# A change to a kernel

A Trainium2 kernel in raw Bass. Each change is traced through the code before it is run; then its result is given, and at the end why.

## The inputs

From the reference program:

~~~python
D_MODEL = 2048
BATCH = 1
SEQ = 256
DEPTH = 1
MIX_WIDTH = D_MODEL
ATTN_WIDTH = MIX_WIDTH // 2
REC_WIDTH = MIX_WIDTH - ATTN_WIDTH
N_ATTN_HEADS = 8
V_HEAD_DIM = ATTN_WIDTH // N_ATTN_HEADS
QK_NOPE_DIM = 128
QK_ROPE_DIM = 64
QK_HEAD_DIM = QK_NOPE_DIM + QK_ROPE_DIM
Q_LORA_RANK = 512
KV_LORA_RANK = 256
ROPE_THETA = 10000.0
Q_BLOCK = 128
N_REC_HEADS = 8
REC_HEAD_DIM = REC_WIDTH // N_REC_HEADS
CONV_WIDTH = 4
LRU_C = 8.0
N_PEER_HEADS = 8
PEER_TOPK = 16
N_KEYS = 128
N_EXPERTS = N_KEYS * N_KEYS
PEER_QUERY_DIM = 256
PEER_HALF = PEER_QUERY_DIM // 2
TOKEN_CHUNK = 128
EPS = 1e-6
OFF_CQ = 0
OFF_CKV = OFF_CQ + Q_LORA_RANK
OFF_KR = OFF_CKV + KV_LORA_RANK
OFF_XR = OFF_KR + QK_ROPE_DIM
OFF_YG = OFF_XR + REC_WIDTH
IN_COLS = OFF_YG + REC_WIDTH
DEPTH_2 = 2
GRID_W = 64
CTX_LEN = 256
D_MLSTM = D_MODEL // 2
N_MLSTM_HEADS = 4
MLSTM_HEAD_DIM = D_MLSTM // N_MLSTM_HEADS
MLSTM_CHUNK = 64
QK_CONV = 3
N_DIR = 2
D_POOL = D_MODEL - D_MLSTM
D_SGU = D_MODEL
def setup_inputs(seed=0):
    out = dict(first_inputs(seed))
    for name, value in second_inputs(seed + 1).items():
        if name != "x":
            out[name + "_2"] = value
    return out
def setup_inputs(seed=0):
    import zlib
    import numpy as np
    out = dict(_drawn_inputs(seed))
    spreads = {}
    factors = {'b_rgate': 4.877,
     'b_igate': 2.826,
     'ffn_norm_g': 7.313,
     'ctx_2': 8.0,
     'c_ctx_2': 6.251,
     'ada_b_2': 5.298,
     'conv_qk_2': 54.424,
     'b_igate_2': 64.0,
     'b_fgate_2': 3.56,
     'mh_norm_g_2': 8.0,
     'pool_scale_2': 8.0,
     'sgu_ln_g_2': 8.0,
     'sgu_ln_b_2': 45.24,
     'b_sp_2': 7.182}
    for name, (base, spread) in spreads.items():
        noise = np.random.default_rng([zlib.crc32(name.encode()), seed]).standard_normal(out[name].shape)
        drawn = base * np.exp(spread * noise) if base else spread * noise
        out[name] = __import__('jax').numpy.asarray(drawn.astype(out[name].dtype))
    for name, factor in factors.items():
        out[name] = (out[name] * factor).astype(out[name].dtype)
    return out
~~~

## The kernel

This version passes the check below. Parts that the changes do not touch are left out, as marked.

~~~python
from contextlib import ExitStack
import numpy as np
import concourse.bass as bass
from concourse import mybir
F32 = mybir.dt.float32
F32R = mybir.dt.float32r
I32 = mybir.dt.int32
U32 = mybir.dt.uint32
ALU = mybir.AluOpType
ACT = mybir.ActivationFunctionType
AX = mybir.AxisListType
P = 128
D = 2048
S = 256
TT = S // P
KD = D // P
# ... lines 17 to 29 left out
NEG = -1.0e30
RING = 4
PIECES = 4
BANKS = 8
# ... lines 34 to 41 stand in the diff
    return n % FIRST_PLACES if n < FIRST_ROWS else (n - FIRST_ROWS + FIRST_PLACES) % ROWS
ADA_ORDER = tuple(range(24))
# ... lines 44 to 55 stand in the diff
COLS = {}
_at = 0
for _name, _n in (("mix_g", 16), ("q_g", 4), ("kv_g", 2), ("attn_g", 8), ("rec_g", 8), ("conv_w", 32),
                  ("conv_b", 8), ("b_rg", 8), ("b_ig", 8), ("lam", 8), ("conv_qk", 48), ("ada_b", 96),
# ... lines 60 to 70 left out
class Plan:
# ... lines 72 to 76 left out
    def units(self, name, n):
        for i in range(n):
            self.unit[name, i] = len(self.unit)
# ... lines 80 to 91 left out
    def ada_slot(self, c, s):
        name = ("ada", c)
# ... lines 94 to 102 left out
    def split_chunk(self, name, c, units, ada=None):
        for i in range(units):
            self.unit[name, c * units + i] = len(self.unit)
        eng = "pool" if name in LO_POOL else "dve"
        for j in range(8):
            self.piece[name, c, j] = len(self.piece)
            self.lo[eng] += 1
            self.piece_lo.append((eng, self.lo[eng]))
            if j % 2:
                self.slot[name, c, j // 2] = len(self.loads)
                self.loads.append((name, c, j // 2, 2048))
                self.release.append(("lo_" + eng, self.lo[eng]))
                if ada is not None:
                    self.ada_slot(ada, j // 2)
# ... lines 117 to 124 left out
    def turn(self, c):
        self.unit["adaT", c] = len(self.unit)
    def ada(self, chunks):
        for n, c in enumerate(chunks):
            self.gemm(("ada", c), 1, 4, 1, 2048)
            if n:
                self.unit["adaT", chunks[n - 1]] = len(self.unit)
        if chunks:
            self.unit["adaT", chunks[-1]] = len(self.unit)
# ... lines 134 to 137 left out
def make_plan():
    p = Plan()
    p.ada(ADA_START)
# ... lines 141 to 151 left out
    for step in range(2 * NH + 2):
# ... lines 153 to 155 left out
        if step in ADA_ATT:
            p.ada((ADA_ATT[step],))
    p.units("rec_ss", 1)
    p.units("attT", 4)
    p.gemm("w_out", 4, 4, 2, 2048)
    p.ada(ADA_OUT)
    p.units("fT", 8)
# ... lines 163 to 172 stand in the diff
        name, c = step
        if name == "l_g":
            p.gemm("l_g", 1, 1, 1, 256)
        else:
            p.split_chunk(name, c, 2, LAT_ADA.get(step))
        if LAT_ADAS[at] is not None:
            p.turn(LAT_ADAS[at])
        if step == ("l_u", 0):
# ... lines 181 to 188 left out
        if step == ("l_zp", 1):
            p.units("rT", 4)
            p.units("yp", 4)
        if step == ("l_z", 0):
# ... lines 193 to 198 left out
    p.ada(ADA_POST)
# ... lines 200 to 206 left out
def build(nc, t, out):
    plan = make_plan()
    ctx = ExitStack()
    with ctx:
# ... lines 211 to 213 left out
        def sem(name):
            if name not in sems:
                sems[name] = ctx.enter_context(nc.semaphore(name))
            return sems[name]
# ... lines 218 to 220 left out
        X = sb("X", TT * D)
        HT = sb("HT", KD * S)
# ... lines 223 to 237 left out
        ada = sb("ada", 2 * 48 * 2)
# ... lines 239 to 255 left out
        IDENT = const("ident")
# ... lines 257 to 260 left out
        x3 = X[:, :].rearrange("p (t n) -> p t n", t=TT)
        xn3 = XN[:, :].rearrange("p (t n) -> p t n", t=TT)
        ht = HT[:, :].rearrange("p (k s) -> p k s", k=KD)
# ... lines 264 to 289 left out
        QT = HT[:, 0:2048].rearrange("p (h s) -> p h s", h=NH)
        KT = HT[:, 2048:4096].rearrange("p (h s) -> p h s", h=NH)
# ... lines 292 to 307 left out
        cand3 = CAND.rearrange("p (h c) -> p h c", h=2)
        HOT = w(11264, 1024)
        EARLY_ROWS = nc.alloc_sbuf_tensor_at("early_rows", [P, PIECES * 2048], F32,
                                             offset=ring_base + 4 * RING * 2048).ap()
# ... lines 312 to 317 stand in the diff
            past = seen.setdefault(row_slot(n), [])
            slot_before.append(past[-1] if past else None)
            past.append(n)
            slot_turn.append(len(past))
        def row_place(n):
# ... lines 323 to 329 stand in the diff
        KC2 = w(16392, 2048).rearrange("p (j s) -> p j s", j=8)
        VC = w(18440, 2056).rearrange("p (t h n) -> p t h n", t=TT, h=MH)
        LIF = w(20496, 1024).rearrange("p (g s) -> p g s", g=2)
        QL2 = w(4096, 2048).rearrange("p (j s) -> p j s", j=8)
# ... lines 334 to 361 left out
        ada_v = ada[:, :].rearrange("p (l k c) -> p l k c", l=2, k=48)
# ... lines 363 to 365 left out
        def bank(key):
            b = plan.unit[key] % BANKS
            return psum[:, 512 * b:512 * b + 512]
        def wait_unit(eng, key):
            u = plan.unit[key]
            eng.wait_ge(sem(f"bank_full{u % BANKS}"), u // BANKS + 1)
        def give(ins, key):
            u = plan.unit[key]
            ins.then_inc(sem(f"bank_free{u % BANKS}"), 1)
        def gave(eng, key):
            u = plan.unit[key]
            eng.wait_ge(sem(f"bank_free{u % BANKS}"), u // BANKS + 1)
        def chain(eng, name):
            count = [0]
            def seq(ins):
                count[0] += 1
                ins.then_inc(sem(name), 1)
                eng.wait_ge(sem(name), count[0])
# ... lines 384 to 386 left out
        def _(sp):
            sp.dma_start(x3, t["x"].rearrange("(t p) n -> p t n", p=P)).then_inc(sem("x_loaded"), 16)
            for n, (name, c, s, width) in enumerate(plan.loads):
                if n >= RING:
                    kind, value = plan.release[n - RING]
                    if kind == "used":
                        sp.wait_ge(sem("slot_used"), value)
                    elif kind in ("lo_dve", "lo_pool"):
                        sp.wait_ge(sem(kind), value)
                    else:
                        sp.wait_ge(sem(f"bank_full{value % BANKS}"), value // BANKS + 1)
# ... lines 398 to 403 left out
            for n in range(2 * TT):
                tt, a = n // 2, slice(D // 2 * (n % 2), D // 2 * (n % 2) + D // 2)
                sp.wait_ge(sem("y_done"), n + 1)
                sp.dma_start(out[tt * P:(tt + 1) * P, a], x3[:, tt, a]).then_inc(sem("stored"), 16)
            sp.wait_ge(sem("stored"), 2 * 16 * TT)
        @block.gpsimd
        def _(pool):
            nc.gpsimd.memset(cond_s[:, 32:64], 0.0).then_inc(sem("cond_zero"), 1)
            nc.gpsimd.memset(XR[:, :, 0:3], 0.0).then_inc(sem("padded"), 1)
            for n, (table, tt, j) in enumerate(ROW_LIST):
                if table == "u" and j % 32 == 0:
# ... lines 415 to 423 left out
                row, full, _ = row_place(n)
# ... lines 425 to 428 left out
                ).then_inc(full, 16)
# ... lines 430 to 451 left out
        def _(pe):
            def open_unit(key):
                u = plan.unit[key]
                if u >= BANKS:
                    pe.wait_ge(sem(f"bank_free{u % BANKS}"), u // BANKS)
                return bank(key)
            def close(ins, key):
                ins.then_inc(sem(f"bank_full{plan.unit[key] % BANKS}"), 1)
# ... lines 460 to 463 left out
            def token_gemm(name, chunks, lhs, slots=4, kps=4, width=512):
                for c in range(chunks):
                    o = [open_unit((name, 2 * c + tt)) for tt in range(TT)]
                    for s in range(slots):
                        sl = slot_of(name, c, s)
# ... lines 469 to 478 left out
            def feature_gemm(name, chunks, rhs):
                for c in range(chunks):
                    o = [open_unit((name, 4 * c + m4)) for m4 in range(4)]
                    for s in range(4):
                        sl = slot_of(name, c, s)
# ... lines 484 to 492 left out
            def split_chunk(name, c, hi, lo, features, later=None, ada=None):
                o = [open_unit((name, 2 * c + i)) for i in range(2)]
                for j in range(8):
                    n = plan.piece[name, c, j]
                    eng, count = plan.piece_lo[n]
                    pe.wait_ge(sem("lo_" + eng), count)
# ... lines 499 to 525 left out
            def ada_slot(c, s):
# ... lines 527 to 530 left out
                sl = slot_of(name, 0, s)
# ... lines 532 to 548 left out
            def ada_group(chunks):
                for n, c in enumerate(chunks):
                    ada_chunk(c)
                    if n:
                        ada_turn(chunks[n - 1])
                if chunks:
                    ada_turn(chunks[-1])
            def gate_gemm(name, rhs):
                sl = slot_of(name, 0, 0)
# ... lines 558 to 574 left out
            def transposes(name, tiles, src, first=0):
                for i in range(first, tiles // 2):
                    o = open_unit((name, i))
                    for kk in range(2):
                        for tt in range(TT):
                            m = nc.tensor.transpose(o[:, kk * S + tt * P:kk * S + (tt + 1) * P],
                                                    src(2 * i + kk, tt), IDENT)
                    close(m, (name, i))
# ... lines 583 to 590 left out
            ada_group(ADA_START)
# ... lines 592 to 606 left out
            for j in range(8):
                o = open_unit(("gates", j))
                for g in range(2):
                    m = nc.tensor.matmul(o[:, g * S:g * S + S], WG[:, g, j, :], xc3[:, j, :], start=True, stop=True)
                close(m, ("gates", j))
            pe.wait_ge(sem("qk_ready"), TT)
            for h in range(NH):
                for i, (n, qs, ks) in enumerate(((DN, lambda tt: qr4[:, tt, h, 0:DN], lambda tt: kv4[:, tt, h, 0:DN]),
                                                 (DR, lambda tt: qr4[:, tt, h, DN:DQ], lambda tt: kr4[:, tt, h, :]))):
                    o = open_unit(("qkT", 2 * h + i))
                    for a, src in enumerate((qs, ks)):
                        for tt in range(TT):
                            m = nc.tensor.transpose(o[0:n, a * S + tt * P:a * S + (tt + 1) * P], src(tt), IDENT)
                    close(m, ("qkT", 2 * h + i))
            pe.wait_ge(sem("qkT_act"), NH)
            pe.wait_ge(sem("qkT_dve"), NH)
            for step in range(2 * NH + 2):
                i = step
                if i < 2 * NH:
                    h, tt = i // 2, i % 2
                    nk = P * (tt + 1)
                    o = open_unit(("score", i))
# ... lines 629 to 631 left out
                    close(m, ("score", i))
                i = step - 1
                if 0 <= i < 2 * NH:
                    pe.wait_ge(sem("prob_ready"), i + 1)
                    o = open_unit(("probT", i))
                    for kt in range(i % 2 + 1):
                        m = nc.tensor.transpose(o[:, kt * P:(kt + 1) * P], PR[:, i % 2, kt * P:(kt + 1) * P], IDENT)
                    close(m, ("probT", i))
                i = step - 2
                if 0 <= i < 2 * NH:
                    pe.wait_ge(sem("probT_ready"), i + 1)
                    o = open_unit(("pv", i))
# ... lines 644 to 646 left out
                    close(m, ("pv", i))
                if step in ADA_ATT:
                    ada_group((ADA_ATT[step],))
            pe.wait_ge(sem("rec_sq"), 1)
            o = open_unit(("rec_ss", 0))
# ... lines 652 to 654 left out
            close(m, ("rec_ss", 0))
# ... lines 656 to 659 left out
            ada_group(ADA_OUT)
# ... lines 661 to 664 left out
            for c in range(4):
                feature_gemm(("pq", c), 1, ht)
                pe.wait_ge(sem("pq_ready"), 4 * c + 4)
                for tt in range(TT):
                    o = open_unit((("psc", c), tt))
                    for a in range(4):
                        k = 4 * c + a
# ... lines 672 to 682 stand in the diff
            wait_split("x2T")
            def latent_chunk(name, c):
                if name == "l_g":
                    split_gates("l_g", LO_EVEN)
                else:
                    split_chunk(name, c, HI, LO_EVEN, name in ("l_q", "l_k"), ada=LAT_ADA.get((name, c)))
                before = LAT_ADAS[LAT.index((name, c))]
                if before is not None:
                    ada_turn(before)
            def m_scores(h):
                for n in (2 * h, 2 * h + 1):
                    r = 4 * (n % 2) + h
                    o = open_unit(("mb", n))
                    m = nc.tensor.matmul(o[:, 0:S], IDENT[0:8, r:r + 1].to_broadcast([8, P]),
                                         GROWS[0:8, 2 + r // 4, 0:S], start=True, stop=True)
                    close(m, ("mb", n))
                for i, kk in enumerate((KC2, KL2)):
                    o = open_unit(("ms", 2 * h + i))
# ... lines 701 to 704 left out
                    close(m, ("ms", 2 * h + i))
            def m_head(h):
                for d in range(2):
                    pe.wait_ge(sem("prob2_ready"), 2 * h + d + 1)
                    for tt in range(TT):
                        key = ("mn", 4 * h + 2 * d + tt)
                        o = open_unit(key)
                        tiles = [0, 1] + ([2, 3] if (tt == 1) == (d == 0) else [2 + tt])
                        for n, kt in enumerate(tiles):
# ... lines 714 to 716 left out
                        close(m, key)
            def gate_rows(name, layer):
                for i in range(4):
                    o = open_unit((name, i))
                    for a in range(4):
                        k = 32 + 4 * i + a
                        m = nc.tensor.matmul(o[:, a * P:(a + 1) * P],
                                             ada_v[:, layer, k, 0:1].to_broadcast([P, P]), IDENT,
                                             start=True, stop=True)
                    close(m, (name, i))
# ... lines 727 to 730 left out
            o = open_unit(("gT", 0))
            for d in range(2):
                for kt in range(4):
                    at = 16 * kt + 8 * d
                    nc.tensor.transpose(o[:, at:at + 8], LIF[0:8, d, kt * P:(kt + 1) * P], IDENT[0:8, 0:8])
                for tt in range(TT):
                    at = 64 + 16 * tt + 8 * d
                    m = nc.tensor.transpose(o[:, at:at + 8], GROWS[0:8, d, tt * P:(tt + 1) * P], IDENT[0:8, 0:8])
            close(m, ("gT", 0))
# ... lines 740 to 748 left out
            latent_chunk("l_zp", 1)
            pe.wait_ge(sem("poolc_loaded"), 16)
            pe.wait_ge(sem("up_ready"), 1)
            for i in range(4):
                o = open_unit(("rT", i))
# ... lines 754 to 758 left out
                close(m, ("rT", i))
            pe.wait_ge(sem("poolw_loaded"), 16)
            pe.wait_ge(sem("rT_ready"), 4)
            for i in range(4):
                tt, pair = i // 2, i % 2
                o = open_unit(("yp", i))
# ... lines 765 to 769 left out
                close(m, ("yp", i))
            latent_chunk("l_z", 0)
            pe.wait_ge(sem("yp_ready"), 1)
            transposes("yT", 8, y_src)
# ... lines 774 to 780 stand in the diff
                split_chunk("w_even", c, HI_Y, LO_Y, False, later="yT" if c == 0 else None)
            ada_group(ADA_POST)
            pe.wait_ge(sem("x3_ready"), 2 * TT)
            transposes("x3T", KD, lambda k, tt: x3[:, tt, k * P:(k + 1) * P])
# ... lines 785 to 788 left out
            for i in range(8):
                tt, pair = i // 4, i % 4
                o = open_unit(("sp", i))
# ... lines 792 to 795 left out
                close(m, ("sp", i))
# ... lines 797 to 803 left out
        def _(act):
            seq = chain(act, "act_done")
            A = nc.scalar.activation
            def evac_T(name, dst, scale=None, bias=None):
                for i in range(0, 8, 2):
                    wait_unit(act, (name, i))
                    src = bank((name, i))
                    for kk in range(2):
                        k = 2 * i + kk
                        kw = {}
                        if scale is not None:
                            kw["scale"] = scale(k)
# ... lines 816 to 823 left out
            def split_T(name, scale=None, bias=None, hi=HI, whole=WHOLE, units=range(0, 8, 2)):
                for i in units:
# ... lines 826 to 830 left out
                    for kk in range(2):
                        k = 2 * i + kk
                        kw = {}
                        if scale is not None:
                            kw["scale"] = scale(k)
# ... lines 836 to 842 left out
                    A(hi[:, 2 * i:2 * i + 2, :], tmp.rearrange("p (a s) -> p a s", a=2), ACT.Copy)\
                        .then_inc(sem(name + "_act"), 1)
            def split_hi(name, c, first=0, last=8):
                for j in range(first, last):
# ... lines 847 to 850 left out
                    if n >= PIECES:
                        kind, value = plan.piece_release[n - PIECES]
                        if kind == "piece":
                            act.wait_ge(sem("piece_used"), value)
                        else:
                            act.wait_ge(sem(f"bank_full{value % BANKS}"), value // BANKS + 1)
                    at = 2048 * (slot % RING) + 1024 * (j % 2)
                    A(split[:, 2048 * (n % PIECES):2048 * (n % PIECES) + 1024], ring[:, at:at + 1024], ACT.Copy)\
# ... lines 859 to 864 left out
            def ada_rows(c):
                key = (("ada", c), 0)
                wait_unit(act, key)
                n = ADA_ORDER.index(c)
                if n:
                    wait_unit(act, ("adaT", ADA_ORDER[n - 1]))
                m = A(ADAROW, bank(key), ACT.Copy)
# ... lines 872 to 874 left out
            def ada_columns(c):
                key = ("adaT", c)
                wait_unit(act, key)
                l, at = c // N_ADA, 4 * (c % N_ADA)
                for a in range(4):
                    m = A(ada_v[:, l, at + a, :], bank(key)[:, 2 * a:2 * a + 2], ACT.Identity,
                          bias=column("ada_b", 48 * l + at + a))
                    if a < 3:
                        m.then_inc(sem("ada_tiles"), 1)
                give(m, key)
            def ada_group(chunks):
                for n, c in enumerate(chunks):
                    ada_rows(c)
                    if n:
                        ada_columns(chunks[n - 1])
                if chunks:
                    ada_columns(chunks[-1])
# ... lines 892 to 895 left out
            for tt in range(TT):
                A(w(2072 + 2048 * tt, 2048), x3[:, tt, :], ACT.Square, accum_out=st(tt)).then_inc(sem("xss_ready"), 1)
# ... lines 898 to 912 left out
            for i in range(6):
                wait_unit(act, ("uq", i))
                m = A(QR[:, i % 2, 512 * (i // 2):512 * (i // 2) + 512], bank(("uq", i)), ACT.Copy)
                give(m, ("uq", i))
            for i in range(8):
                wait_unit(act, ("ukv", i))
                m = A(KV[:, i % 2, 512 * (i // 2):512 * (i // 2) + 512], bank(("ukv", i)), ACT.Copy)
                give(m, ("ukv", i))
            for i in range(8):
                wait_unit(act, ("in_y", i))
                m = A(YG[:, S * i:S * i + S], bank(("in_y", i))[:, 0:S], ACT.Gelu)
# ... lines 924 to 932 left out
            seq(A(st(20, 8), st(20, 8), ACT.Exp, scale=-1.0))
            A(st(20, 8), st(20, 8), ACT.Ln, bias=1.0).then_inc(sem("softplus_ln"), 1)
            act.wait_ge(sem("decay_rate"), 1)
            for j in range(8):
                seq(A(GA[:, S * j:S * j + S], RR[:, S * j:S * j + S], ACT.Exp, scale=st(28 + j)))
            for j in range(8):
                m = A(RR[:, S * j:S * j + S], RR[:, S * j:S * j + S], ACT.Tanh, scale=st(36 + j))
                m.then_inc(sem("tanh_ready"), 1)
            for h in range(NH):
                wait_unit(act, ("qkT", 2 * h))
                src = bank(("qkT", 2 * h))
                seq(A(QT[:, h, :], src[:, 0:S], ACT.Copy))
                m = A(KT[:, h, :], src[:, S:2 * S], ACT.Copy)
# ... lines 946 to 957 left out
            def prob_T(i):
                nk = P * (i % 2 + 1)
                wait_unit(act, ("probT", i))
                m = A(PT[:, i % 2, 0:nk], bank(("probT", i))[:, 0:nk], ACT.Copy)
# ... lines 962 to 964 left out
            def att_out(i):
                act.wait_ge(sem("recip_ready"), i + 1)
                wait_unit(act, ("pv", i))
                m = A(AO[:, i % 2, (i // 2) * P:(i // 2 + 1) * P], bank(("pv", i))[:, 0:P], ACT.Copy, scale=st(80 + i))
                give(m, ("pv", i))
            for step in range(2 * NH + 2):
# ... lines 971 to 973 left out
                if step in ADA_ATT:
                    ada_group((ADA_ATT[step],))
# ... lines 976 to 981 left out
            act.dma_start(x3, t["x"].rearrange("(t p) n -> p t n", p=P)).then_inc(sem("x_loaded"), 16)
# ... lines 983 to 985 left out
            ada_group(ADA_OUT)
            for tt in range(TT):
                act.wait_ge(sem("x1_ready"), 7 + tt)
                A(w(6144 + 2048 * tt, 2048), x3[:, tt, :], ACT.Square, accum_out=st(8 + tt)).then_inc(sem("fss_ready"), 1)
            evac_T("fT", ht)
            for c in range(4):
                for i in range(4):
                    key = (("pq", c), i)
                    wait_unit(act, key)
                    m = A(PQ[:, 4 * c + i, :], bank(key)[:, 0:S], ACT.Copy)
# ... lines 996 to 998 left out
                for tt in range(TT):
                    key = (("psc", c), tt)
                    wait_unit(act, key)
                    m = A(SS[:, tt, 4 * c:4 * c + 4, :], bank(key), ACT.Copy)
                    give(m, key)
                    gave(act, key)
                    act.sem_inc(sem("psc_ready"), 1)
            wait_unit(act, (("pq", 3), 3))
            act.dma_start(HT[:, :], t["ctxT"]).then_inc(sem("ctx_loaded"), 16)
            def gate_exp(tt):
# ... lines 1009 to 1016 stand in the diff
            for k in range(KD):
                m = A(ht[:, k, :], ht[:, k, :], ACT.Identity, scale=ada_v[:, 0, 16 + k, 1:2], bias=ada_v[:, 0, k, 1:2])
                m.then_inc(sem("ctx_ready"), 1)
# ... lines 1020 to 1027 left out
            def value_evac(name, dst):
                for i in range(4):
                    c, tt = i // 2, i % 2
                    wait_unit(act, (name, i))
                    m = A(dst[:, tt, 2 * c:2 * c + 2, 0:MD], bank((name, i)).rearrange("p (a s) -> p a s", a=2), ACT.Copy)
# ... lines 1033 to 1044 stand in the diff
            def ln_squares(n, x, junk):
                act.wait_ge(sem("ln_mean"), n)
                for tt in range(TT):
                    if tt:
# ... lines 1049 to 1051 left out
            def value_chunk(c):
                for i in (2 * c, 2 * c + 1):
                    wait_unit(act, ("l_v", i))
                    m = A(VL[:, i % 2, 2 * c:2 * c + 2, 0:MD], bank(("l_v", i)).rearrange("p (a s) -> p a s", a=2),
                          ACT.Copy)
                    give(m, ("l_v", i))
                    gave(act, ("l_v", i))
# ... lines 1059 to 1070 left out
            def gate_rows_l(c):
                gate_evac("l_g", S)
                seq(A(GROWS[0:8, 0, :], LIF[0:8, 1, :], ACT.Abs))
                seq(A(GROWS[0:8, 0, :], GROWS[0:8, 0, :], ACT.Exp, scale=-1.0))
# ... lines 1075 to 1082 left out
            def z_chunk(c):
                for i in (2 * c, 2 * c + 1):
                    wait_unit(act, ("l_z", i))
                    if i == 0:
                        act.wait_ge(sem("og_used"), 1)
                    m = A(ZT[c][:, i % 2, :], bank(("l_z", i)), ACT.Silu)
                    give(m, ("l_z", i))
                    gave(act, ("l_z", i))
                act.sem_inc(sem("zt_ready"), 1)
            def latent_hi(name, c, evac=None):
                at = LAT.index((name, c))
                turned = LAT_ADAS[at - 1] if at else None
                if name == "l_g":
                    slot = plan.slot["l_g", 0, 0]
                    act.wait_ge(sem(f"slot_full{slot % RING}"), 16 * (slot // RING + 1))
                    A(GATE_W[:, 0:256], ring[:, 2048 * (slot % RING):2048 * (slot % RING) + 256], ACT.Copy)\
# ... lines 1099 to 1101 left out
                if turned is not None:
                    ada_columns(turned)
                if evac is not None:
                    evac(LAT[at - 1][1])
                if LAT_ADAS[at] is not None:
# ... lines 1107 to 1118 stand in the diff
            latent_hi("l_v", 0)
            gate_rows_l(0)
            conv_silu(KL2, 24)
            latent_hi("l_v", 1, value_chunk)
            latent_hi("l_u", 0, value_chunk)
            act.wait_ge(sem("guard_sum"), 1)
            A(GROWS[0:8, 0:2, 0:S], GROWS[0:8, 0:2, S:2 * S], ACT.Exp, scale=-1.0).then_inc(sem("rows_ready"), 1)
            latent_hi("l_u", 1, l_u)
            dec_exps(0)
            l_u(1)
            latent_hi("l_o", 0)
            dec_exps(1)
            l_o(0)
            latent_hi("l_o", 1)
            dec_exps(2)
            l_o(1)
            latent_hi("l_zp", 0)
# ... lines 1136 to 1141 left out
            l_zp(0)
            latent_hi("l_zp", 1)
            l_zp(1)
            for i in range(4):
                wait_unit(act, ("rT", i))
                m = A(RT[:, 2 * i:2 * i + 2, :], bank(("rT", i)), ACT.Copy)
                give(m, ("rT", i))
                gave(act, ("rT", i))
                act.sem_inc(sem("rT_ready"), 1)
            latent_hi("l_z", 0)
            latent_hi("l_z", 1, z_chunk)
            split_T("yT", hi=HI_Y, whole=WHOLE_Y, units=(0, 2))
            z_chunk(1)
            act.dma_start(LNG, t["ln_g0"].to_broadcast([P, D])).then_inc(sem("ln_loaded"), 16)
            act.dma_start(LNB, t["ln_b0"].to_broadcast([P, D])).then_inc(sem("ln_loaded"), 16)
            split_T("yT", hi=HI_Y, whole=WHOLE_Y, units=(4, 6))
            split_hi("w_even", 0)
            for i in range(4):
                wait_unit(act, ("gb0", i))
                m = A(GBC[:, 512 * i:512 * i + 512], bank(("gb0", i)), ACT.Copy)
# ... lines 1162 to 1166 left out
            ln_squares(1, x3, w(12328, 2048))
            ada_group(ADA_POST)
            for c in (20, 21) + ADA_POST:
                gave(act, ("adaT", c))
# ... lines 1171 to 1175 left out
            split_T("x3T", scale=lambda k: ada_v[:, 1, 16 + k, 0:1], bias=lambda k: ada_v[:, 1, k, 0:1])
            def odd_evac(c):
                dst, f = ((V3, ACT.Copy), (U3, ACT.Copy), (Z3, ACT.Silu))[c // 4]
# ... lines 1179 to 1203 left out
            for i in range(4):
                wait_unit(act, ("gb1", i))
                m = A(GBC1[:, 512 * i:512 * i + 512], bank(("gb1", i)), ACT.Copy)
# ... lines 1207 to 1211 left out
            ln_squares(3, x3, XN[:, 2048:4096])
        @block.vector
        def _(dve):
            seq = chain(dve, "dve_done")
            V = nc.vector
            TS, STT, TT_ = V.tensor_scalar, V.scalar_tensor_tensor, V.tensor_tensor
            def rstd(dst, src, n, eps):
# ... lines 1219 to 1224 left out
                for step in range(3):
                    seq(TT_(t_, y, y, ALU.mult))
                    seq(TT_(t_, t_, v, ALU.mult))
                    seq(STT(y if step < 2 else dst, t_, 1.5, y, ALU.add, ALU.mult))
            def evac_T(name, dst, scale=None, bias=None):
                for i in range(1, 8, 2):
                    wait_unit(dve, (name, i))
                    src = bank((name, i))
                    for kk in range(2):
                        k = 2 * i + kk
                        part = src[:, kk * S:kk * S + S]
                        if bias is not None:
                            m = TS(dst[:, k, :], part, scale(k), bias(k), ALU.mult, ALU.add)
                        elif scale is not None:
                            m = TS(dst[:, k, :], part, scale(k), None, ALU.mult)
                        else:
                            m = V.tensor_copy(dst[:, k, :], part)
# ... lines 1242 to 1246 left out
            def split_T(name, lo, scale=None, bias=None, hi=HI, whole=WHOLE, units=range(1, 8, 2)):
                for i in units:
# ... lines 1249 to 1251 left out
                    for kk in range(2):
                        k = 2 * i + kk
                        part, o = src[:, kk * S:kk * S + S], tmp[:, kk * S:kk * S + S]
# ... lines 1255 to 1457 left out
            for i in range(8):
                wait_unit(dve, ("w_out", i))
                dst = x3[:, i % 2, 512 * (i // 2):512 * (i // 2) + 512]
# ... lines 1461 to 1465 left out
            for tt in range(TT):
                dve.wait_ge(sem("fss_ready"), tt + 1)
                rstd(st(15), st(8 + tt), D, EPS)
                STT(xn3[:, tt, :], x3[:, tt, :], st(15), GF, ALU.mult, ALU.mult).then_inc(sem("fn_ready"), 1)
# ... lines 1470 to 1476 left out
            def top16(rows):
                first = [post(V.max(v[:, 0:8], data)) for v, idx, data in rows]
                done = []
                for (v, idx, data), n in zip(rows, first):
# ... lines 1481 to 1484 left out
                first = []
                for (v, idx, data), n in zip(rows, done):
                    dve.wait_ge(sem("top_done"), n)
                    first.append(post(V.max(v[:, 8:16], data)))
                for (v, idx, data), n in zip(rows, first):
# ... lines 1490 to 1492 left out
            def topk(c, tt):
# ... lines 1494 to 1502 left out
                pg = PGATE[:, tt * P + 32 * c:tt * P + 32 * c + 32]
# ... lines 1504 to 1518 left out
                post(STT(EIDX[:, tt * P + 32 * c:tt * P + 32 * c + 32], PICK[:, 0:32], float(NKEY), PICK[:, 32:64],
# ... lines 1520 to 1524 left out
            def gates(tt):
                pg = PGATE[:, tt * P:(tt + 1) * P].rearrange("p (h n) -> p h n", h=PH)
# ... lines 1527 to 1530 left out
            def dots(tt, first, last):
                for j in range(first, last):
                    row, full, value = row_place(ROW_AT["u", tt, j])
                    dve.wait_ge(full, value)
                    c = tt * P + j
                    V.tensor_tensor_reduce(out=row, in0=row, in1=xn3[:, tt, :], scale=1.0,
                                           scalar=0.0, op0=ALU.mult, op1=ALU.add, accum_out=PACT[:, c:c + 1])\
                        .then_inc(sem("row_used"), 1)
            def dots_done(n):
                dve.wait_ge(sem("row_used"), n)
                dve.sem_inc(sem("dots_ready"), 1)
            def conv_unit(name, i, dst, c0, per=1):
# ... lines 1543 to 1547 left out
                seq(STT(y[:, 1:S], x_[:, 0:S - 1], column("conv_qk", c0 + i), y[:, 1:S], ALU.mult, ALU.add))
                m = STT(y[:, 0:S - 1], x_[:, 1:S], column("conv_qk", 32 + c0 + i), y[:, 0:S - 1], ALU.mult, ALU.add)
                if half == per - 1:
                    give(m, key)
                    gave(dve, key)
# ... lines 1553 to 1558 stand in the diff
            dots(0, 4, 10)
            topk(2, 0)
            dots(0, 10, 16)
            topk(3, 0)
            dots(0, 16, 22)
            gates(0)
# ... lines 1565 to 1591 stand in the diff
                split_lo(name, c, 0, 3)
                for args in units[0:2]:
                    conv_unit(*args)
                split_lo(name, c, 3, 5)
# ... lines 1596 to 1598 left out
            split_lo("l_q", 0)
            lo_and_conv("l_q", 1, [("l_q", i, QL2, 0, 2) for i in range(4)])
            lo_and_conv("l_k", 0, [("l_q", i, QL2, 0, 2) for i in range(4, 8)])
            lo_and_conv("l_k", 1, [("l_k", i, KL2, 8, 2) for i in range(4)])
# ... lines 1603 to 1606 left out
            lo_and_conv("l_v", 0, [("l_k", i, KL2, 8, 2) for i in range(4, 8)])
            split_lo("l_v", 1)
# ... lines 1609 to 1616 left out
            seq(STT(lf, lf, 0.0, GROWS[0:8, 1, :], ALU.min, ALU.subtract))
            g0, g1, g2, g3 = (GROWS[0:8, i, :] for i in range(4))
            zero8 = const("zeros")[0:8, 0:1].to_broadcast([8, S])
            for g, rev in ((g0, False), (g1, True)):
                first = 0.0
                for part in range(2):
                    a = slice(S * part, S * part + S)
# ... lines 1624 to 1626 left out
                    seq(V.tensor_tensor_scan(o, d0, zero8, first, ALU.add, ALU.add))
                    first = g[:, S * part:S * part + 1] if rev else g[:, S * part + S - 1:S * part + S]
            seq(TT_(lf, li, g1, ALU.subtract))
            seq(TT_(li, li, g0, ALU.subtract))
            for g, src, rev in ((g2, li, False), (g3, lf, True)):
                first = 0.0
                for part in range(2):
                    a = slice(S * part, S * part + S)
# ... lines 1635 to 1637 left out
                    seq(V.tensor_tensor_scan(o, d0, zero8, first, ALU.max, ALU.add))
                    first = g[:, S * part:S * part + 1] if rev else g[:, S * part + S - 1:S * part + S]
# ... lines 1640 to 1678 left out
            def weights(n):
                h, d = n // 2, n % 2
                dve.wait_ge(sem("decay_exp"), n + 1)
                for i in range(2):
                    wait_unit(dve, ("ms", 2 * h + i))
                    m = STT(DEC[d][:, 2 * i:2 * i + 2, :], bank(("ms", 2 * h + i)).rearrange("p (a s) -> p a s", a=2),
# ... lines 1685 to 1758 left out
            def post(name, gb, g, b, junks, centred, ready, gb_ready):
# ... lines 1760 to 1773 left out
                for tt in range(TT):
                    STT(junks[tt], x3[:, tt, :], st(280 + tt), g, ALU.add, ALU.mult).then_inc(sem("ln_centred"), 1)
# ... lines 1776 to 1836 left out
    after = np.where(p[:, None] >= p[None, :], 0.0, NEG)
# ... lines 1838 to 1914 left out
~~~

## The check

Each version is built for the chip and then run in the instruction-level simulator with its race detector on. The run must end, and the outputs must be finite and agree with the reference within bounds. A version can fail by a data race, a semaphore race, a deadlock, NaN or inf, wrong values, a read of memory that it has not written, or a refusal by the build. The simulator fills memory that was never written with NaN and refuses most reads of bytes that still belong to an earlier tile.

## Change 1, to the kernel above

~~~diff
--- before.py
+++ after.py
@@ -34,8 +34,9 @@
 ROWS = 10
 N_ADA = 3 * D // 512
 ROW_LIST = [("u", 0, j) for j in range(P)]
-ROW_LIST += [("u", 1, _j) for _j in range(P)]
-ROW_LIST += [("v", _tt, _j) for _tt in range(TT) for _j in range(P)]
+for _j in range(P):
+    ROW_LIST += [("v", 0, _j), ("u", 1, _j)]
+ROW_LIST += [("v", 1, _j) for _j in range(P)]
 ROW_AT = {row: n for n, row in enumerate(ROW_LIST)}
 FIRST_ROWS, FIRST_PLACES = 18, 6
 def row_slot(n):
@@ -44,12 +45,12 @@
 ADA_START = (0,)
 ADA_ATT = {2 * n - 1: n for n in range(1, 9)}
 ADA_OUT = (9, 10)
-ADA_PEER = (11, 12, 13, 14)
 ADA_POST = (22, 23)
 LAT = (("l_q", 0), ("l_q", 1), ("l_k", 0), ("l_k", 1), ("l_g", 0), ("l_v", 0), ("l_v", 1), ("l_u", 0), ("l_u", 1),
        ("l_o", 0), ("l_o", 1), ("l_zp", 0), ("l_zp", 1), ("l_z", 0), ("l_z", 1))
-LAT_FIRST = 15
-LAT_ADA = {("l_q", 0): 16, ("l_k", 0): 17, ("l_v", 0): 18, ("l_u", 0): 19, ("l_o", 0): 20, ("l_zp", 0): 21}
+LAT_FIRST = 11
+LAT_ADA = {("l_q", 0): 12, ("l_q", 1): 13, ("l_k", 0): 14, ("l_k", 1): 15, ("l_v", 0): 16, ("l_v", 1): 17,
+           ("l_u", 0): 18, ("l_o", 0): 19, ("l_zp", 0): 20, ("l_z", 0): 21}
 LAT_ADAS = (LAT_FIRST,) + tuple(LAT_ADA.get(step) for step in LAT)
 LAT_HEAD = {("l_u", 1): 0, ("l_o", 0): 1, ("l_o", 1): 2, ("l_zp", 0): 3}
 LO_POOL = ("l_u", "l_o", "l_zp", "l_z")
@@ -163,10 +164,10 @@
     for c in range(4):
         p.gemm(("pq", c), 1, 4, 4, 2048)
         p.units(("psc", c), TT)
-    p.ada(ADA_PEER)
     p.gemm("c_k", 2, 4, 4, 2048)
     p.gemm("c_g", 1, 1, 1, 256)
     p.gemm("c_v", 2, 4, 2, 2048)
+    p.units("vacc", 4)
     p.units("x2T", 8)
     p.gemm(("ada", LAT_FIRST), 1, 4, 1, 2048)
     for at, step in enumerate(LAT):
@@ -312,6 +313,8 @@
         ROW = [w(14336, 2048), w(12288, 2048)]
         ROW += [EARLY_ROWS[:, 2048 * i:2048 * i + 2048] for i in range(4)]
         ROW += [w(2048 * i, 2048) for i in range(4)]
+        DIAGS = 4
+        DIAG = [HT[:, P * i:P * i + P] for i in range(DIAGS)]
         slot_turn, slot_before = [], []
         seen = {}
         for n in range(len(ROW_LIST)):
@@ -323,7 +326,15 @@
             slot = row_slot(n)
             return ROW[slot], sem(f"row_full{slot}"), 16 * slot_turn[n]
         def row_taken(eng, n):
-            eng.wait_ge(sem("row_used"), n + 1)
+            table, tt, j = ROW_LIST[n]
+            if (table, tt) == ("v", 0):
+                if j == P - 1:
+                    wait_unit(eng, ("vacc", 3))
+                else:
+                    eng.wait_ge(sem("row_added"), j + 1)
+            else:
+                first = {("u", 0): 0, ("u", 1): P, ("v", 1): 2 * P}[table, tt]
+                eng.wait_ge(sem("row_used"), first + j + 1)
         EIDX = w(21568, 256).bitcast(I32)
         PGATE = w(21824, 256)
         PACT = w(22080, 256)
@@ -672,11 +683,22 @@
                         m = nc.tensor.matmul(o[:, a * P:(a + 1) * P], PQ[:, k, tt * P:(tt + 1) * P], KEYS[:, k, :],
                                              start=True, stop=True)
                     close(m, (("psc", c), tt))
-            ada_group(ADA_PEER)
             pe.wait_ge(sem("ctx_ready"), KD)
             feature_gemm("c_k", 2, ht)
             gate_gemm("c_g", ht)
             token_gemm("c_v", 2, ht)
+            o = [open_unit(("vacc", c)) for c in range(4)]
+            for j in range(P):
+                row, full, value = row_place(ROW_AT["v", 0, j])
+                pe.wait_ge(sem("diag_ready"), j + 1)
+                pe.wait_ge(full, value)
+                for c in range(4):
+                    m = nc.tensor.matmul(o[c], DIAG[j % DIAGS], row[:, 512 * c:512 * c + 512],
+                                         start=(j == 0), stop=(j == P - 1))
+                    if j == P - 1:
+                        close(m, ("vacc", c))
+                if j < P - 1:
+                    m.then_inc(sem("row_added"), 1)
             pe.wait_ge(sem("xlat_ready"), TT)
             transposes("x2T", KD, lambda k, tt: x3[:, tt, k * P:(k + 1) * P])
             ada_chunk(LAT_FIRST)
@@ -774,7 +796,7 @@
             latent_chunk("l_z", 1)
             pe.wait_ge(sem("ym_ready"), 1)
             transposes("yT", KD, y_src, first=4)
-            pe.wait_ge(sem("ada0_ready"), 1)
+            pe.wait_ge(sem("gate0_ready"), 1)
             gate_rows("gb0", 0)
             wait_split("yT", 2)
             for c in range(4):
@@ -1009,8 +1031,7 @@
                 act.wait_ge(sem("topd_ready"), tt + 1)
                 A(PGATE[:, tt * P:(tt + 1) * P], PGATE[:, tt * P:(tt + 1) * P], ACT.Exp).then_inc(sem("tope_ready"), 1)
             gate_exp(0)
-            ada_group(ADA_PEER)
-            for c in ADA_PEER:
+            for c in ADA_OUT:
                 gave(act, ("adaT", c))
             act.sem_inc(sem("ada0_ready"), 1)
             act.wait_ge(sem("ctx_loaded"), 16)
@@ -1033,12 +1054,20 @@
                     give(m, (name, i))
                 gave(act, (name, 3))
             value_evac("c_v", VC)
-            gate_exp(1)
             act.wait_ge(sem("conv_ready"), 8)
             A(KC2, KC2, ACT.Silu).then_inc(sem("convs_done"), 1)
-            for tt in range(TT):
-                act.wait_ge(sem("dots_ready"), tt + 1)
-                A(PACT[:, tt * P:(tt + 1) * P], PACT[:, tt * P:(tt + 1) * P], ACT.Gelu).then_inc(sem("gelu_ready"), 1)
+            gate_exp(1)
+            for part, (a, b) in enumerate(((0, 96), (96, P))):
+                act.wait_ge(sem("dots_ready"), part + 1)
+                A(PACT[:, a:b], PACT[:, a:b], ACT.Gelu).then_inc(sem("gelu_ready"), 1)
+            for j in range(P):
+                if j in (0, 96):
+                    act.wait_ge(sem("weights_ready"), 1 if j == 0 else 2)
+                if j >= DIAGS:
+                    act.wait_ge(sem("row_added"), j - DIAGS + 1)
+                A(DIAG[j % DIAGS], IDENT, ACT.Copy, scale=PACT[:, j:j + 1]).then_inc(sem("diag_ready"), 1)
+            act.wait_ge(sem("dots_ready"), 3)
+            A(PACT[:, P:2 * P], PACT[:, P:2 * P], ACT.Gelu).then_inc(sem("gelu_ready"), 1)
             act.wait_ge(sem("xlat_ready"), TT)
             act.dma_start(POOLC, t["pool_c"]).then_inc(sem("poolc_loaded"), 16)
             split_T("x2T", scale=lambda k: ada_v[:, 0, 16 + k, 0:1], bias=lambda k: ada_v[:, 0, k, 0:1])
@@ -1107,12 +1136,16 @@
                     ada_rows(LAT_ADAS[at])
                 if name != "l_g":
                     split_hi(name, c, 4, 8)
+            def gate_columns():
+                gave(act, ("adaT", 11))
+                act.sem_inc(sem("gate0_ready"), 1)
             l_u = lat_evac(UP, "l_u", ACT.Copy, "up_ready")
             l_o = lat_evac(OG, "l_o", ACT.Sigmoid, "og_ready")
             l_zp = lat_evac(ZP, "l_zp", ACT.Silu, "zp_ready")
             latent_hi("l_q", 0)
             latent_hi("l_q", 1)
             latent_hi("l_k", 0)
+            gate_columns()
             conv_silu(QL2, 16)
             latent_hi("l_k", 1)
             latent_hi("l_g", 0)
@@ -1553,6 +1586,9 @@
                     dve.sem_inc(sem("conv_ready"), per)
                 else:
                     seq(m)
+            def row_weights(part, a, b):
+                dve.wait_ge(sem("gelu_ready"), part + 1)
+                TT_(PACT[:, a:b], PACT[:, a:b], PGATE[:, a:b], ALU.mult).then_inc(sem("weights_ready"), 1)
             topk(0, 0)
             dots(0, 0, 4)
             topk(1, 0)
@@ -1565,27 +1601,36 @@
             for c in range(4):
                 topk(c, 1)
                 dots(0, 22 + 8 * c, 30 + 8 * c)
-            dots(0, 54, P)
-            dots_done(P)
             for i in range(8):
                 conv_unit("c_k", i, KC2, 8)
-            dots(1, 0, 64)
+            dots(0, 54, 96)
+            dots_done(96)
+            dots(0, 96, 100)
+            row_weights(0, 0, 96)
+            dots(0, 100, P)
+            dots_done(P)
+            dots(1, 0, 2)
+            row_weights(1, 96, P)
+            dots(1, 2, 64)
             gates(1)
             dots(1, 64, P)
             dots_done(2 * P)
-            for tt in range(TT):
-                dve.wait_ge(sem("gelu_ready"), tt + 1)
-                sl = slice(tt * P, (tt + 1) * P)
-                seq(TT_(PACT[:, sl], PACT[:, sl], PGATE[:, sl], ALU.mult))
-                for j in range(P):
-                    n = ROW_AT["v", tt, j]
-                    row, full, value = row_place(n)
-                    dve.wait_ge(full, value)
-                    c = tt * P + j
-                    STT(x3[:, tt, :], row, PACT[:, c:c + 1], x3[:, tt, :], ALU.mult, ALU.add)\
-                        .then_inc(sem("row_used"), 1)
-                    dve.wait_ge(sem("row_used"), n + 1)
-                dve.sem_inc(sem("xlat_ready"), 1)
+            for c in range(4):
+                a = slice(512 * c, 512 * c + 512)
+                wait_unit(dve, ("vacc", c))
+                m = TT_(x3[:, 0, a], bank(("vacc", c)), x3[:, 0, a], ALU.add)
+                give(m, ("vacc", c))
+                gave(dve, ("vacc", c))
+            dve.sem_inc(sem("xlat_ready"), 1)
+            row_weights(2, P, 2 * P)
+            dve.wait_ge(sem("weights_ready"), 3)
+            for j in range(P):
+                row, full, value = row_place(ROW_AT["v", 1, j])
+                dve.wait_ge(full, value)
+                STT(x3[:, 1, :], row, PACT[:, P + j:P + j + 1], x3[:, 1, :], ALU.mult, ALU.add)\
+                    .then_inc(sem("row_used"), 1)
+                dve.wait_ge(sem("row_used"), 2 * P + j + 1)
+            dve.sem_inc(sem("xlat_ready"), 1)
             dve.wait_ge(sem("ada0_ready"), 1)
             split_T("x2T", LO_EVEN, scale=lambda k: ada_v[:, 0, 16 + k, 0:1], bias=lambda k: ada_v[:, 0, k, 0:1])
             def lo_and_conv(name, c, units):
~~~

### Trace

1. Hunks in order.
- ROW_LIST: u0 x128, then v0/u1 alternating, then v1.
- ADA tables: ADA_PEER is gone, LAT_FIRST is 11, and LAT_ADA carries 12 to 21 on ten steps, the last on ("l_z", 0).
- Plan: `p.ada(ADA_PEER)` is dropped and four "vacc" units are added before x2T.
- build: DIAG is four 128-column pieces of HT.
- row_taken: v0 rows use `row_added` or vacc 3, the others `row_used`.
- PE: the ada group is removed, a vacc matmul loop is added, and gb0 waits on `gate0_ready`.
- ACT: `ada0_ready` follows ADA_OUT; gelu is in three parts; a diagonal loop and gate_columns are added.
- DVE: convs move before dots(0, 54, ..); row_weights is added; v0 is summed from PSUM and v1 by STT.

2. DIAG bytes. HT[:, 0:512] covers ht k = 0 and 1, which c_k, c_g and c_v read. ACT writes DIAG only after `value_evac("c_v", VC)`, which waits for all four c_v units. Matmuls complete in program order, so the earlier reads are over. DIAG is overwritten at j only after `row_added >= j-3`, that is, after the matmul of row j-4. At j = 4 the wait is 1, and at j = 127 it is 124. PE waits `diag_ready >= j+1`. Closed.

3. Operands. ACT.Copy with a [P,1] scale pointer already occurs in att_out. The matmul has a 128x128 F32 stationary and a 512-column F32 moving operand, with one 2 KiB bank per c. The four groups sit in four different banks, so `start=(j == 0)` clears no neighbour's bits. Diagonal transposed times row gives weight times row. Correct.

4. Row supply. u0 uses n = 0..127; v0 j is n = 128+2j and u1 j is n = 129+2j. There are ten places. Could DVE wait for a row behind an unconsumed v0 row? Before row_weights(1), DVE takes only u1 rows 0 and 1 (n = 129, 131), whose places were held by u0 rows 119 and 121, already taken. Weights 1 needs gelu 2, which needs dots_ready 2, posted after dots(0, 100, P). ACT has nothing from DVE outstanding there except conv_ready and topd_ready, both earlier on DVE. After that DIAG 0..127 run freely. No cycle.

5. Counts. `row_used` rises 128 for u0, 128 for u1, then 128 for v1; row_taken's bases 0, P, 2P match. `row_added` reaches 127, and j = 127 is covered by vacc 3 full. dots_ready goes 1 (96 dots), 2 (128), 3 (256); gelu_ready and weights_ready each reach 3. PGATE 0..127 is ready from gates(0), and gates(1) precedes row_weights(2). Sound. The pool's guard at `j % 32 == 0` has its wait left out, so no claim rests on it.

6. vacc release. DVE adds bank c to x3[:, 0, a], then give and gave, so each of the four banks gets its one free increment. xlat_ready is raised once here and once after v1, total TT = 2. Matches.

7. Gate columns. gb0 reads layer 0 columns 32..47, chunks 8..11. Chunk 11's columns run in latent_hi("l_q", 1); gate_columns comes after latent_hi("l_k", 0) and waits for adaT 11. x2T needs columns 0..31, chunks 0..7, all before ADA_OUT. Good.

8. Ada chain through LAT. The indices are l_q 0,1; l_k 2,3; l_g 4; l_v 5,6; l_u 7,8; l_o 9,10; l_zp 11,12; l_z 13,14. LAT_ADAS is one place shifted: [0]=11, [1]=12, [2]=13, [3]=14, [4]=15, [5]=None, [6]=16, [7]=17, [8]=18, [9]=None, [10]=19, [11]=None, [12]=20, [13]=None, [14]=21, with [15]=None for l_z 1.
First trips: at = 0, ACT ada_rows(11), PE turns 11 after the l_q 0 chunk. At = 1, `turned = LAT_ADAS[0]` = 11, so columns(11), then rows(12), whose wait on adaT 11 is met. PE then turns 12. Back-to-back chunks therefore do not lock.
Middle: at = 7, columns(16), rows(17); at = 8, columns(17), rows(18); at = 9, columns(18). Fine.

9. Last trips. At = 12 (l_zp 1): rows(20). At = 13 (l_z 0): turned is LAT_ADAS[12] = 20, columns(20). At = 14 (l_z 1): turned is LAT_ADAS[13] = None, then rows(21); PE executes `ada_turn(before)` with before = 21 after that chunk, filling unit ("adaT", 21). Who empties it? latent_hi would do so at index 15, but LAT has only 15 entries, 0..14. Before the change, 21 rode on l_zp 0, LAT_ADAS[12], and its columns ran in latent_hi("l_z", 0).

10. Does a later line call ada_columns(21)? The printed ACT lines after latent_hi("l_z", 1, z_chunk) begin with split_T, z_chunk(1), two DMAs, split_T, split_hi, the gb0 evacuation, ln_squares and `ada_group(ADA_POST)`; none of the printed lines after these calls ada_columns. ADA_POST is (22, 23); that group calls columns only for 22 and 23. The unprinted lines are unchanged, and in the passing version columns(21) had already run with its one give, so a second call there would have put an extra free increment on that bank. Nothing printed supplies it.

11. Consequence. `give(m, ("adaT", 21))` never runs, so bank_free of bank u % 8 stays one short. The next PE open of that bank, unit u+8, waits for `u // BANKS + 1` increments. After the turn come yT units, gb0's four and w_even's (two per chunk over four chunks), more than eight units, so PE stops. If the bank's successor were somehow passed, ACT's own `gave(act, ("adaT", 21))` in the `(20, 21) + ADA_POST` loop needs the same increment. Columns 36..39 of layer 1 (21 - 12 = 9, at = 36) also stay unwritten, but their readers (gate_rows gb1) stand behind the stall.

12. Weighing. The row and diagonal machinery closes. The unmatched PSUM unit for ada chunk 21 is certain on every schedule and leads to PE and ACT waiting for ever, before any output is complete. The unwritten columns would be met only afterwards. The forecast is a hang.

Verdict before the run: it deadlocks (chance of passing: 5 in 100).

### Result

The version deadlocked.

~~~text
DeadlockException: Deadlock detected!
simulate(): machine quiescent with 35 timeline(s) still parked — deadlock:
  core 0 I-11918: parked on SemWait { wait: SyncWait { sync_type: semaphore, id: 178, ant_name: Some("piece_used"), wait_mode: sem_ge_imm, wait_value: Some(99), wait_reg: None }, receive_overhead_ns: 8 }
  core 0 I-15809: parked on SemWait { wait: SyncWait { sync_type: semaphore, id: 136, ant_name: Some("hi_ready"), wait_mode: sem_ge_imm, wait_value: Some(117), wait_reg: None }, receive_overhead_ns: 7 }
  core 0 I-2890: parked on SemWait { wait: SyncWait { sync_type: semaphore, id: 139, ant_name: Some("x3T_act"), wait_mode: sem_ge_imm, wait_value: Some(1), wait_reg: None }, receive_overhead_ns: 35 }
[cut]
~~~

## Trying a fix

Steps 9 to 11 found it. `hi_ready` 117 and ACT's `piece_used` 99 (14·7+1) are w_even pieces 4 and 0. PE likely never reaches w_even: gb0 unit 3 is adaT 21's unit plus eight. ACT must empty adaT 21 before `split_hi("w_even", 0)`; the message is cut.

~~~diff
--- before.py
+++ after.py
@@ -1186,4 +1186,5 @@
             split_T("yT", hi=HI_Y, whole=WHOLE_Y, units=(0, 2))
             z_chunk(1)
+            ada_columns(LAT_ADA["l_z", 0])
             act.dma_start(LNG, t["ln_g0"].to_broadcast([P, D])).then_inc(sem("ln_loaded"), 16)
             act.dma_start(LNB, t["ln_b0"].to_broadcast([P, D])).then_inc(sem("ln_loaded"), 16)
~~~

PE turns chunk 21 right after l_z 1, before any wait on the later yT tiles, so the new ACT call can finish. Its single `give` frees the bank for gb0 unit 3 and also satisfies the later `gave` for 21, and columns 36 to 39 of layer 1 get written. Unit and load order stay as they were. The remaining risk is a race or wrong value in the new row or gate code, which the hang may have hidden. Chance of passing: 84 in 100.

The patched version passed the check.

The run confirms that emptying chunk 21 ends the hang, and no second fault shows under the simulator (not run on a chip). The patch cures the fault and gives up no part of the change. Placing 21 on `("l_zp", 1)` is another place to mend, not tried. Two of the try's readings rest on left-out lines: the 7 in "14·7+1" on the piece releases, and `gb0` unit 3 on the plan's unit order.

## Why change 1 failed

The deciding rule is in the code: every opened unit needs its `give` before the bank's next `open_unit`, and ACT gives a turned unit only one `latent_hi` later, through `turned = LAT_ADAS[at - 1]`. Before the change 21 sat on `("l_zp", 0)`, with entries of `LAT` still to come. A chip would hang too, because the Trainium skill's page on debugging hangs names unsatisfiable semaphore waits as a cause (not run).

The trace in hindsight. The forecast was right, and by the real cause. Step 9 decided it by running the shifted `LAT_ADAS` to its end; step 10 searched for another call that empties the unit and step 11 followed the missing increment to PE. Step 10 rested partly on left-out ACT lines, argued from the count in the passing version; the repair, one added call, confirms it. The patched version keeps the row order, the four diagonals and the `vacc` units unchanged, which settles the doubts of steps 2 to 7 under the simulator only. Step 5's left-out pool guard also did no harm there.

To carry over. When a table shifts work along a software pipeline whose consumer looks one entry back, run the last entry by hand: an item placed on the final producing step needs a drain after the loop, or its PSUM unit is never freed.
